# A change to a kernel

A Trainium2 kernel in raw Bass. Each change is traced through the code before it is run; then its result is given, and at the end why.

## The inputs

From the reference program:

~~~python
D_MODEL = 1024
BATCH = 1
SEQ = 512
DEPTH = 2
GRID_W = 64
CTX_LEN = 256
N_MIXERS = 4
GROUP_W = D_MODEL // N_MIXERS
MIX_W = N_MIXERS * GROUP_W
HEAD_DIM = 64
N_FOURIER = GROUP_W // HEAD_DIM
N_DIFF = GROUP_W // HEAD_DIM
DIFF_QK = HEAD_DIM // 2
DIFF_V = HEAD_DIM
N_NA = GROUP_W // HEAD_DIM
NA_KH_MAX = 8
NA_KW = 16
N_GMLP = GROUP_W // HEAD_DIM
CHUNK = 128
D_FF = 2816
CONV_W = 3
ROPE_BASE = 10000.0
Q_BLOCK = 128
EPS = 1e-6
IN_W = GROUP_W + 3 * GROUP_W + 3 * GROUP_W + 2 * GROUP_W
A_HEADS = 8
A_KV_HEADS = 2
A_HEAD_DIM = 64
A_WIDTH = A_HEADS * A_HEAD_DIM
IDX_HEADS = 8
IDX_DIM = 32
TOPK_MAX = 256
ROPE_THETA = 500000.0
ROPE_FRACTION = 4
SC_WIDTH = 512
SC_CONV = 3
RW_HEADS = 8
RW_HEAD_DIM = 64
RW_WIDTH = RW_HEADS * RW_HEAD_DIM
RW_W_LORA = 64
RW_A_LORA = 64
RW_G_LORA = 128
RW_IN = 3 * RW_WIDTH + RW_W_LORA + RW_A_LORA + RW_G_LORA
RW_GN_EPS = 64e-5
N_BRANCH = 3
BRANCH_WIDTH = 512
FFN_CONV = 3
RMS_EPS = 1e-6
POS_OFFSET_MAX = 4096
N_IN = sum(IN_SIZES)
def setup_inputs(seed=0):
    out = dict(first_inputs(seed))
    for name, value in second_inputs(seed + 1).items():
        if name != "x":
            out[name + "_2"] = value
    return out
def setup_inputs(seed=0):
    import zlib
    import numpy as np
    out = dict(_drawn_inputs(seed))
    spreads = {}
    factors = {'g_mix': 4.42,
     'g_ffn': 3.213,
     'diff_qn': 8.0,
     'diff_kn': 8.0,
     'diff_subln': 19.977,
     'na_qn': 8.0,
     'na_kn': 8.0,
     'na_rpb': 44.782,
     'gmlp_norm': 7.207,
     'gmlp_b': 7.324,
     'ffn_conv_b': 3.436,
     'b_gate_2': 7.65,
     'rw_k_k_2': 197.639,
     'rw_ln_w_2': 40.448,
     'rw_ln_b_2': 36.51,
     'norm_ffn_2': 13.396,
     'norm_final_2': 23.195,
     'norm_mix_2': 2.927,
     'rw_r_k_2': 3.626}
    for name, (base, spread) in spreads.items():
        noise = np.random.default_rng([zlib.crc32(name.encode()), seed]).standard_normal(out[name].shape)
        drawn = base * np.exp(spread * noise) if base else spread * noise
        out[name] = jnp.asarray(drawn.astype(out[name].dtype))
    for name, factor in factors.items():
        out[name] = (out[name] * factor).astype(out[name].dtype)
    return out
~~~

## The kernel

This version passes the check below. Parts that the changes do not touch are left out, as marked.

~~~python
from contextlib import ExitStack
import math
import numpy as np
import concourse.bass as bass
from concourse import mybir
F32 = mybir.dt.float32
F32R = mybir.dt.float32r
I32 = mybir.dt.int32
ALU = mybir.AluOpType
ACT = mybir.ActivationFunctionType
AX = mybir.AxisListType.X
MUL, ADD, SUB, MAXO, MINO = ALU.mult, ALU.add, ALU.subtract, ALU.max, ALU.min
# ... lines 13 to 34 left out
def constant_columns():
# ... lines 36 to 56 left out
    parts["cos1"] = np.tile(np.cos(ang).T.astype(np.float32), (8, 1))
    sin = np.sin(ang).T.astype(np.float32)
# ... lines 59 to 72 left out
    at, cols = {}, 0
    for k, v in parts.items():
        at[k] = (cols, v.shape[1])
# ... lines 76 to 103 left out
    def at(self, *point):
        return self.sem, self.value[point] if Counting.over else self.value.get(point, 0)
# ... lines 106 to 117 left out
def program(nc, d):
    ctx = ExitStack()
    with ctx:
# ... lines 121 to 206 left out
        mod_v, lam_v, u_v, hs_v, pw_v, lin_v, head_v, rot_v, loc_v, soft_v, wt_v, sub_v, wlo_v, split_v, res_v, ffn_v, rope_v, idx_v, rw_v, gate_v = (
            signal(n) for n in ("mod_v", "lam_v", "u_v", "hs_v", "pw_v", "lin_v", "head_v", "rot_v", "loc_v", "soft_v", "wt_v", "sub_v",
                                "wlo_v", "split_v", "res_v", "ffn_v", "rope_v", "idx_v", "rw_v", "gate_v"))
        silu_g, sq_g, qm_g, tb_g, loc_g, wlo_g, split_g, ffn_g, rw_g, gate_g, diag_g = (
            signal(n) for n in ("silu_g", "sq_g", "qm_g", "tb_g", "loc_g", "wlo_g", "split_g", "ffn_g", "rw_g", "gate_g", "diag_g"))
        def pipeline(units, beside=None):
            flight = []
            for u in [*units] + [None] * 8:
                for g in list(flight):
                    if next(g, None) is None:
                        flight.remove(g)
                if u is not None and next(u, None) is not None:
                    flight.append(u)
                if beside is not None:
                    next(beside, None)
# ... lines 222 to 410 left out
        def vector_lam(e, w, l):
            lv = lamv[:, 128 * l:128 * l + 128].rearrange("p (a b c) -> p a b c", a=2, b=2)
# ... lines 413 to 416 left out
            e.tensor_tensor(l2, lv[:, :, 0, :], lv[:, :, 1, :], MUL).then_inc(*lam_v.up(l, "prod"))
# ... lines 418 to 511 left out
        def unit_of(l, kind, j=0):
            return next(p for p, u in enumerate(proj_units(l)) if u[0] == kind and u[2] == j)
# ... lines 514 to 963 left out
        def vector_attend(e, w, l):
# ... lines 965 to 1002 left out
            def item(it):
                if it[0] == "stat":
# ... lines 1005 to 1010 left out
                    e.tensor_scalar(rs[:, a:b, :], rs[:, a:b, :], 1 / 64, None, MUL).then_inc(*loc_v.up(l, "mean", a))
# ... lines 1012 to 1060 left out
        def scalar_attend(e, w, l):
# ... lines 1062 to 1100 left out
            def item(it):
                if it[0] == "stat":
                    a, b = it[1][0], it[1][-1] + 1
                    w.wait_ge(loc_v.at(l, "mean", a))
# ... lines 1105 to 1291 left out
        def tensor_fed(e, w, L, n, out, pieces, ready, order=None):
# ... lines 1293 to 1302 left out
        def tensor_fed_two(e, w, L, n, outs, pieces, high_ready, low_ready_, order=None):
# ... lines 1304 to 1328 left out
        def y_made(l, k):
            last = len(att_units(l)) - 1
            own = {0: [loc_v.at(l, "fp", p, 0, "out") for p in range(2 - l)], 1: [loc_v.at(l, "fp", p, 1, "out") for p in range(2 - l)],
# ... lines 1332 to 1334 left out
            return [*own[k], *own[6], *own[7], pv_a.at(l, last)]
# ... lines 1336 to 1403 left out
        def vector_ffn_norm(e, w, L):
# ... lines 1405 to 1408 left out
            def plain(k):
                for i, (X, c, m, s) in enumerate(segs_of(L)):
# ... lines 1411 to 1413 left out
                    e.scalar_tensor_tensor(out=f_plain(L, k)[:, c:c + m], in0=X[:, k, :], scalar=GF[:, k, s:s + 1] if L < 2 else
# ... lines 1415 to 1469 left out
        def view_of(L, what, x, y):
            return next(n for a, b, n in ffn_steps(L) if (a, b) == (what, x)) + y
# ... lines 1472 to 1476 left out
        def act_free(L, i):
# ... lines 1478 to 1480 left out
            c = next(c for c, (a, b) in enumerate(chunks_of(width(L))) if a <= i - size < b)
# ... lines 1482 to 1516 left out
        def tensor_ffn(e, w, L, beside):
# ... lines 1518 to 1522 left out
            for what, x, n in ffn_steps(L):
                if what == "up":
                    def pieces(k):
                        return [(FHn[:, k, c:c + m], FLn[:, k, c:c + m], c) for c, m in cols_of(L)]
                    if x == 0:
                        next(beside, None)
# ... lines 1529 to 1533 left out
                        next(beside, None)
                        continue
                    for j in range(2):
                        next(beside, None)
# ... lines 1538 to 1556 left out
        def scalar_ffn(e, w, L, beside):
# ... lines 1558 to 1560 left out
            for what, x, n in ffn_steps(L):
# ... lines 1562 to 1567 left out
                for j in range(2):
                    if L == 0 or j == 0:
                        next(beside, None)
# ... lines 1571 to 1589 left out
        def vector_ffn(e, w, L, beside):
            N = width(L)
            for what, x, n in ffn_steps(L):
                if what == "down":
                    lastc = x == len(chunks_of(N)) - 1
                    for jj in range(8):
                        vector_feed(e, w, L, n + jj + 3)
                        pr = ffn_psum(L, "down", x, jj)
                        for i, (X, c, m, s) in enumerate(segs_of(L)):
                            w.wait_ge(fed.at(L, n + jj))
                            point = (L, "ffn", jj, i) if lastc else (L, "ffn", x, jj, i)
                            if L < 2:
                                e.scalar_tensor_tensor(out=X[:, jj, :], in0=pr[:, c:c + m], scalar=mods(L)[0][:, 40 + jj, s:s + 1],
                                                       in1=X[:, jj, :], op0=MUL, op1=ADD).then_inc(*res_v.up(*point))
                            else:
                                e.tensor_tensor(X[:, jj, :], X[:, jj, :], pr[:, c:c + m], ADD).then_inc(*res_v.up(*point))
                    continue
                for j in range(2):
                    if L == 0 or j == 0:
                        next(beside, None)
# ... lines 1610 to 1818 left out
        def units_at(s):
            first = next(i for i, x in enumerate(PLAN2) if x[2] == 0)
# ... lines 1821 to 2007 left out
            e.tensor_scalar(MB[:, 0, 0:128], C("tri"), -1.0, None, MUL).then_inc(*idx_v.up(L, "mb", 0))
            for s, (sc, acc, _, halves, rounds, sel) in enumerate(PLAN2):
                u, t, v = units_at(s)
                before = units_at(s - 1)[0]
                if u is not None:
                    masked(u)
                for qi, it in rounds:
                    largest(qi, it)
                if before is not None:
                    w.wait_ge(soft_a.at(L, before, "exp", 1))
                    e.reciprocal(stat2(before)[2], stat2(before)[1]).then_inc(*soft_v.up(L, before, "inv"))
                for y in PLAN2[s - 1][3] if s else ():
                    if y % 6 == 3:
                        taps(y // 6)
                if sel:
                    selection(sel)
                if t is not None and ATT2[t][0] == 3:
                    w.wait_ge(turn_mm.at(L, t, 0), pv_mm.at(L, t - 2))
                    e.tensor_copy(weights2(t, 0), bank(4)).then_inc(*wt_v.up(L, t, 0))
        def gpsimd_attend2(e, w, L):
            def gated(x):
                ft, nm = conv_of(x)
                cu, u = conv_bufs(ft)
                if nm == 0:
                    w.wait_ge(idx_a.at(L, "conv", x), idx_a.at(L, "conv", x - 1))
                    e.tensor_tensor(cu, cu, u, MUL).then_inc(*qm_g.up(L, "prod", ft))
                elif nm == 1:
                    y = Y2[:, 4 + ft, :]
                    w.wait_ge(idx_a.at(L, "conv", x), idx_v.at(L, "tap0", ft))
                    e.tensor_tensor(y, y, u, MUL).then_inc(*qm_g.up(L, "yb", ft))
            for s, (sc, acc, _, halves, _, _) in enumerate(PLAN2):
                u, t, v = units_at(s)
                if sc and sc[1] == 0:
                    qi = sc[0]
                    w.wait_ge(*([idx_mm.at(L, "acc", qi - 1)] if qi > 1 else
                                [lin_v.at(L, "wi"), rot_v.at(L, P_VALUES - 1, "out"), rot_v.at(L, P_VALUES - 2, "out")]))
                    e.tensor_tensor(DI, C("ident").rearrange("p (o c) -> p o c", o=1).to_broadcast([P, 8, 128]),
                                    WI[:, qi, :].rearrange("p (h o) -> p h o", o=1).to_broadcast([P, 8, 128]), MUL).then_inc(*qm_g.up(L, "di", qi))
                for y in halves:
                    if y % 2:
                        gated(y // 2)
                    else:
                        gpsimd_feed(e, w, L, F_CONV + 2 + y // 2)
        def attended(L):
            return [pv_a.at(L, len(ATT2) - 1), qm_g.at(L, "yb", 3)]
        LW, LG = C("cos1"), C("sin1")
        omu, oka = tiny[:, 0:14], tiny[:, 14:18]
        def cells(o, n=512):
            return ar[:, B0 + o:B0 + o + n]
        R, KF, VV, KN, AA, LL, GT = (cells(512 * i) for i in range(7))
        GG, BON = [cells(512 * i) for i in (7, 8)], [cells(512 * i) for i in (9, 10)]
        at, bt, kt, rt = (cells(512 * i) for i in range(11, 15))
        def mats(o):
            return cells(o).rearrange("p (z c) -> p z c", z=8)
        def paired(o):
            return cells(o, 1024).rearrange("p (z x c) -> p z x c", z=8, x=2)
        AW, BR = paired(7680), paired(8704)
        atk, W1, btk, RBT = AW[:, :, 0, :], AW[:, :, 1, :], BR[:, :, 0, :], BR[:, :, 1, :]
        ktk, vtk, AT, RKT, XS, Mt, Nt = (mats(9728 + 512 * i) for i in range(7))
        MN = cells(9728 + 512 * 5, 1024).rearrange("p (x z c) -> p z x c", x=2, z=8)
        T2 = cells(13312, 1024).rearrange("p (x z c) -> p x z c", x=2, z=8)
        TM, TTM = T2[:, 0, :, :], T2[:, 1, :, :]
        OFF = cells(14336, 2560).rearrange("p (v z c) -> p v z c", v=5, z=8)
        AKT, DT, EG = Mt, XS, AT
        TLW, TSQ, TLP, TGI, TU, TYT, TYC = ((hcf[:, 512 * i:512 * i + 512] if i < 4 else xcf[:, 512 * i - 2048:512 * i - 1536]) for i in range(7))
        def many(name, n=8):
            return C(name).rearrange("p (o c) -> p o c", o=1).to_broadcast([P, n, 64])
        def by(ap, n=64):
            return ap.rearrange("p (z c) -> p z c", c=n)
# ... lines 2077 to 2084 stand in the diff
            for again in range(2):
                turn = 0
                for name, n in BACK:
                    turn += n == 2 and turn % 2
                    b = turn % 6
                    at_[name] = (b, sorted({last.get(b + i, (0, "")) for i in range(n)}, key=str))
                    for i in range(n):
                        last[b + i] = (again, name)
                    turn += n
            return {name: (b, [(again - 1, x) for again, x in before]) for name, (b, before) in at_.items()}
        BACK_BANK = back_banks()
        def front_bank(name, pp=1):
            return bank({"k": 4, "r": 5}[name]) if pp == 0 and name in ("k", "r") else bank(FRONT_BANK[name])
        def back_ps(name, n=1):
            b = BACK_BANK[name][0]
            return ps[:, b:b + n, :].rearrange("p b c -> p (b c)")
        def split_ps(name):
            b = BACK_BANK[name][0]
            return ps[:, b:b + 2, 0:256].rearrange("p x (t c) -> p t x c", t=4)
        def back_taken(L, pp, name):
            if name[0] in ("X", "S") or name[:3] == "tok" or name == "W1":
                return [rw_a.at(L, pp, *name) if name[0] == "X" else rw_v.at(L, pp, *name) if name[0] == "S" else rw_a.at(L, pp, name)]
            if name == "MN":
                return [rw_a.at(L, pp, "M"), rw_v.at(L, pp, "N")]
            if name in ("mean", "var"):
                if pp == 0:
                    return back_free(L, 0, name)
                return [rw_a.at(L, pp - 1, "ln") if name == "var" else rw_v.at(L, pp - 1, "yd")]
            last = {"AT": "TTM0", "DP": "P", "Y": "y0", "YS": "yT"}
            return [rw_v.at(L, pp, *name) if name[0] == "T" and name != "TM" else rw_v.at(L, pp, last[name] if name in last else name)]
        def back_free(L, pp, name):
            out = []
            for before, x in BACK_BANK[name][1]:
                out += back_taken(L, pp + before, x) if pp + before >= 0 else [*attended(L), rw_v.at(L, 0, "K"), rw_v.at(L, 0, "R")]
            return out
        def tensor_finish(e, w, L, pp):
            def free(name):
                return back_free(L, pp + 1, name) if pp < 3 else [rw_v.at(L, pp, "yT")]
            def out(name):
                return back_ps(name) if pp < 3 else bank(0 if name == "mean" else 2)
            w.wait_ge(*free("mean"), rw_v.at(L, pp, "yT"))
            e.matmul(out("mean"), C("b64"), TYT, start=True, stop=True).then_inc(*rw_mm.up(L, pp, "mean"))
            yield 1
            w.wait_ge(*free("var"), rw_a.at(L, pp, "yc"))
            e.matmul(out("var"), C("b64"), TYC, start=True, stop=True).then_inc(*rw_mm.up(L, pp, "var"))
            yield 1
        def scalar_finish(e, w, L, pp):
            w.wait_ge(rw_v.at(L, pp, "yd"), *([rw_v.at(L, pp - 1, "yn")] if pp else []))
            e.activation(TYC, TYT, ACT.Square).then_inc(*rw_a.up(L, pp, "yc"))
            yield 1
            if pp >= 2:
                table(e, LOG_EXP)
            w.wait_ge(rw_mm.at(L, pp, "var"))
            e.activation(TYC, back_ps("var") if pp < 3 else bank(2), ACT.Ln, bias=C("e64")).then_inc(*rw_a.up(L, pp, "ln"))
            w.wait_ge(rw_a.at(L, pp, "ln"))
            e.activation(TYC, TYC, ACT.Exp, scale=-0.5).then_inc(*rw_a.up(L, pp, "rstd"))
            yield 1
        def vector_finish(e, w, L, pp):
            f = 4 * (L - 2) + pp
            w.wait_ge(rw_mm.at(L, pp, "mean"), rw_v.at(L, pp, "yT"))
            e.tensor_tensor(TYT, TYT, back_ps("mean") if pp < 3 else bank(0), SUB).then_inc(*rw_v.up(L, pp, "yd"))
            yield 1
            yield 1
            w.wait_ge(rw_a.at(L, pp, "rstd"))
            e.tensor_tensor(TYT, TYT, TYC, MUL).then_inc(*rw_v.up(L, pp, "yn"))
            w.wait_ge(rw_v.at(L, pp, "yn"))
            e.tensor_scalar(TYT, TYT, vc("rw_ln_w_2", f), vc("rw_ln_b_2", f), MUL, ADD).then_inc(*rw_v.up(L, pp, "yl"))
            yield 1
# ... lines 2153 to 2157 left out
        def interleaved(front, back, last=iter(())):
            for _ in front(0):
                pass
            for pp in range(4):
                b, f = back(pp), front(pp + 1) if pp < 3 else last
                next(b)
                for _ in b:
                    next(f, None)
# ... lines 2166 to 2169 left out
        def tensor_rwkv(e, w, L):
# ... lines 2171 to 2184 left out
            def front(pp):
# ... lines 2186 to 2189 left out
                w.wait_ge(rw_v.at(L, pp - 1, "G") if pp else rw_v.at(L, "lw"), (in_lora, 16 * (L - 1)), rw_a.at(L, "tanh"))
                e.matmul(front_bank("w"), lora[0:64, c:c + 128], LW[0:64, :], start=True, stop=True).then_inc(*rw_mm.up(L, pp, "w"))
                w.wait_ge(rw_v.at(L, pp - 1, "bonus") if pp else rw_v.at(L, "lg"))
                e.matmul(front_bank("a"), lora[64:128, c:c + 128], LW[64:128, :], start=True, stop=True).then_inc(*rw_mm.up(L, pp, "a"))
                yield 1
                for q in range(4) if pp else ():
                    w.wait_ge(rw_a.at(L, pp, "lw"))
                    quarter(q, pp, "k")
                    if q < 3:
                        yield 1
                yield 1
                if pp:
                    w.wait_ge(rw_a.at(L, pp, "AA"))
                for q in range(4):
                    quarter(q, pp, "r")
                    if q == 2 + (pp == 0):
                        w.wait_ge(rw_a.at(L, pp, "AA"), rw_v.at(L, pp, "K"), rw_g.at(L, pp, "sq"))
                        e.matmul(front_bank("sq"), C("b64"), TSQ, start=True, stop=True).then_inc(*rw_mm.up(L, pp, "sq"))
                    if q < 3:
                        yield 1
                yield 1
                w.wait_ge(rw_v.at(L, pp, "sq"))
                for q in range(4):
                    quarter(q, pp, "v")
                    if q < 3:
                        yield 1
                yield 1
                w.wait_ge(rw_v.at(L, pp, "R"), rw_v.at(L, pp, "bon"))
                e.matmul(front_bank("bon"), C("b64"), BON[pp % 2], start=True, stop=True).then_inc(*rw_mm.up(L, pp, "bon"))
                yield 1
                w.wait_ge(rw_v.at(L, pp, "V"), rw_a.at(L, "sig"))
                e.matmul(front_bank("g"), lora[:, 512 + c:512 + c + 128], LG, start=True, stop=True).then_inc(*rw_mm.up(L, pp, "g"))
            def back(pp):
                UNITS = [(t, hh, s) for t in range(4) for hh in range(2) for s in range(2)]
                def rows(s):
                    return slice(64 * s, 64 * s + 64)
                def gram(name, a, b, *ready):
                    pr = back_ps(name, 2)
                    w.wait_ge(*back_free(L, pp, name), *ready)
                    for t, hh, s in UNITS:
                        c, o = 128 * t + 64 * s, 512 * hh + 64 * t
                        mm = e.matmul(pr[rows(s), o:o + 64], a[rows(hh), c:c + 64], b[rows(hh), c:c + 64], start=True, stop=True)
                    mm.then_inc(*rw_mm.up(L, pp, name))
                at_, bt_, kt_, rt_ = (rw_v.at(L, pp, x) for x in ("at", "bt", "kt", "rt"))
                gram("TM", at, bt, at_, bt_)
                gram("AT", bt, at)
                for name, src, ready in (("tok0", at, at_), ("tok1", bt, bt_), ("tok2", kt, kt_), ("tok3", VV, rw_v.at(L, pp, "V"))):
                    pr = back_ps(name)
                    w.wait_ge(*back_free(L, pp, name), ready)
                    for t in range(4):
                        mm = e.transpose(pr[:, t * 128:t * 128 + 128], src[:, t * 128:t * 128 + 128], C("ident"))
                    mm.then_inc(*rw_mm.up(L, pp, name))
                gram("AK", kt, at, kt_)
                yield 1
                fin = tensor_finish(e, w, L, pp - 1) if pp else iter(())
                for lv in range(1, 6):
                    for h in range(2):
                        pr = back_ps(("X", lv, h))
                        w.wait_ge(*back_free(L, pp, ("X", lv, h)), rw_g.at(L, pp, "off", lv) if lv > 1 else rw_v.at(L, pp, "off1"),
                                  rw_v.at(L, pp, "T", lv - 1, h) if lv > 1 else rw_g.at(L, pp, "TM"))
                        for z in range(4 * h, 4 * h + 4):
                            for s in range(2):
                                mm = e.matmul(pr[rows(s), (z % 4) * 64:(z % 4) * 64 + 64], OFF[rows(s), lv - 1, z, :], TM[rows(s), z, :],
                                              start=True, stop=True)
                        mm.then_inc(*rw_mm.up(L, pp, "X", lv, h))
                    if lv == 1:
                        pr = back_ps("W1")
                        w.wait_ge(*back_free(L, pp, "W1"), rw_v.at(L, pp, "AK"), rw_a.at(L, pp, "tok3"))
                        for t, hh, s in UNITS:
# ... lines 2259 to 2266 stand in the diff
                                  rw_v.at(L, pp, "T", lv - 1, h) if lv > 1 else rw_v.at(L, pp, "TTM"))
                        for z in range(4 * h, 4 * h + 4):
                            c = (z % 4) * 64
                            if lv < 5:
                                for s in range(2):
                                    e.matmul(pr[rows(s), c:c + 64], TTM[rows(s), z, :], XS[rows(s), z, :], start=True, stop=True)
                            for s in range(2):
                                mm = e.matmul(pr[rows(s), 256 + c:256 + c + 64], XS[rows(s), z, :], TTM[rows(s), z, :], start=True, stop=True)
                        mm.then_inc(*rw_mm.up(L, pp, "T", lv, h))
# ... lines 2276 to 2281 stand in the diff
                for t, hh, s in UNITS:
                    z = 2 * t + hh
                    mm = e.matmul(pr[rows(s), z * 128:z * 128 + 128], TTM[rows(s), z, :], AW[rows(s), z, :, :].rearrange("p x c -> p (x c)"),
                                  start=True, stop=True)
                mm.then_inc(*rw_mm.up(L, pp, "MN"))
                yield 1
                pr = back_ps("DP", 2)
                w.wait_ge(*back_free(L, pp, "DP"), rw_a.at(L, pp, "M"), rw_v.at(L, pp, "N"), rw_a.at(L, pp, "tok1"), rw_v.at(L, pp, "RB"))
                for t, hh, s in UNITS:
                    o, z = 512 * s + 128 * t, 2 * t + hh
                    mm = e.matmul(pr[rows(hh), o:o + 128], Mt[rows(s), z, :], BR[rows(s), z, :, :].rearrange("p x c -> p (x c)"),
                                  start=True, stop=True)
                mm.then_inc(*rw_mm.up(L, pp, "DP"))
                pr = back_ps("E", 2)
                w.wait_ge(*back_free(L, pp, "E"), rw_a.at(L, pp, "tok2"))
                for t, hh, s in UNITS:
                    o, z = 512 * s + 64 * t, 2 * t + hh
                    e.matmul(pr[rows(hh), o:o + 64], btk[rows(s), z, :], Nt[rows(s), z, :], start=True, stop=False)
                    mm = e.matmul(pr[rows(hh), o:o + 64], ktk[rows(s), z, :], vtk[rows(s), z, :], start=False, stop=True)
                mm.then_inc(*rw_mm.up(L, pp, "E"))
                yield 1
                for c in range(1, 7):
                    w.wait_ge(*back_free(L, pp, ("S", c)), rw_v.at(L, pp, "DT"), rw_v.at(L, pp, "S", c - 1) if c > 1 else rw_v.at(L, pp, "E"))
                    for hh in range(2):
                        mm = e.matmul(back_ps(("S", c))[rows(hh), 0:64], DT[rows(hh), c, :], EG[rows(hh), c - 1, :], start=True, stop=True)
                    mm.then_inc(*rw_mm.up(L, pp, "S", c))
                    yield 1
                pr = back_ps("Y", 2)
                w.wait_ge(*back_free(L, pp, "Y"), rw_v.at(L, pp, "RK"))
                for t, hh, s in UNITS:
                    c, z = 512 * s + 64 * t, 2 * t + hh
                    o = pr[rows(hh), c:c + 64]
                    e.matmul(o, vtk[rows(s), z, :], RKT[rows(s), z, :], start=True, stop=False)
                    mm = e.matmul(o, Nt[rows(s), z, :], RBT[rows(s), z, :], start=False, stop=True)
                mm.then_inc(*rw_mm.up(L, pp, "Y"))
                w.wait_ge(*back_free(L, pp, "YS"))
                for c in range(1, 8):
                    w.wait_ge(rw_v.at(L, pp, "S", c - 1) if c > 1 else rw_v.at(L, pp, "E"), rw_v.at(L, pp, "P"))
                    for hh in range(2):
                        mm = e.matmul(back_ps("YS")[rows(hh), c * 64:c * 64 + 64], EG[rows(hh), c - 1, :], rt[rows(hh), c * 64:c * 64 + 64],
                                      start=True, stop=True)
                mm.then_inc(*rw_mm.up(L, pp, "YS"))
            interleaved(front, back, tensor_gates0(e, w, L))
        def scalar_rwkv(e, w, L):
            l = L - 2
            def shifted(name, dst, src, f, *ready):
                w.wait_ge(*ready, rw_v.at(L, "omu"))
                e.activation(dst, src, ACT.Copy, scale=omu[:, f:f + 1]).then_inc(*rw_a.up(*name))
            F = L
            table(e, SIGMOID)
            scalar_feed(e, w, F, F_PAIR)
            shifted((L, "lw"), LW, bank(6), 12, fed.at(L, F_LORA))
            shifted((L, "lg"), LG, bank(7), 13, fed.at(L, F_LORA + 1))
            w.wait_ge(rw_v.at(L, "lw"))
            e.activation(LW[0:64, :], LW[0:64, :], ACT.Tanh).then_inc(*rw_a.up(L, "tanh"))
            w.wait_ge(rw_v.at(L, "lg"))
            e.activation(LG, LG, ACT.Sigmoid).then_inc(*rw_a.up(L, "sig"))
            for n in (1, 2):
                scalar_feed(e, w, F, F_PAIR + n)
            def keys(pp):
                shifted((L, pp, "K"), KF, front_bank("k", pp), 4 + pp, fed.at(L, pair_view(pp, "k")),
                        *([rw_v.at(L, pp - 1, "bon"), rw_v.at(L, pp - 1, "kt")] if pp else []))
                if pp:
                    scalar_feed(e, w, F, pair_view(pp + 1, "k"))
            def front(pp):
                if pp:
                    table(e, SIGMOID)
                else:
# ... lines 2350 to 2386 left out
            def back(pp):
# ... lines 2388 to 2393 left out
                fin = scalar_finish(e, w, L, pp - 1) if pp else iter(())
                for lv in range(1, 6):
                    for h in range(2):
                        w.wait_ge(rw_mm.at(L, pp, "X", lv, h))
                        if lv > 1:
                            w.wait_ge(rw_mm.at(L, pp, "T", lv - 1, h))
                        e.activation(XS[:, 4 * h:4 * h + 4, :], by(back_ps(("X", lv, h))[:, 0:256]), ACT.Copy).then_inc(*rw_a.up(L, pp, "X", lv, h))
                    if lv == 1:
                        w.wait_ge(rw_mm.at(L, pp, "W1"))
                        e.activation(W1, by(back_ps("W1")), ACT.Copy).then_inc(*rw_a.up(L, pp, "W1"))
                    next(fin, None)
# ... lines 2405 to 2413 left out
        def vector_rwkv(e, w, L):
# ... lines 2415 to 2430 left out
                e.tensor_scalar(KN, KF, vc("rw_k_k_2", 4 * l + pp), None, MUL).then_inc(*rw_v.up(L, pp, "KN"))
            def front(pp):
                if pp == 0:
                    keys(0)
                yield 1
                w.wait_ge(rw_a.at(L, pp, "lw"))
                if pp:
                    w.wait_ge(rw_a.at(L, pp - 1, "GT"), rw_a.at(L, pp - 1, "gi"))
                e.tensor_tensor_scan(LL, C("reset"), TLW, 0.0, MUL, ADD).then_inc(*rw_v.up(L, pp, "L"))
                mine(L, pp, "L")
                if pp:
                    w.wait_ge(rw_v.at(L, pp - 1, "at"))
                e.tensor_tensor(TLP, LL, TLW, SUB).then_inc(*rw_v.up(L, pp, "lp"))
                yield 1
                w.wait_ge(rw_a.at(L, pp, "AA"), rw_v.at(L, "oka"))
                e.tensor_scalar(TU, AA, vc("rw_k_a_2", 4 * l + pp), oka[:, pp:pp + 1], MUL, ADD).then_inc(*rw_v.up(L, pp, "u"))
                yield 1
                yield 1
                yield 1
                if pp:
                    keys(pp)
                yield 1
                mine(L, pp, "u")
                e.tensor_tensor(KF, KF, TU, MUL).then_inc(*rw_v.up(L, pp, "kf"))
                yield 1
                yield 1
                w.wait_ge(rw_mm.at(L, pp, "sq"))
                e.tensor_scalar(TSQ, front_bank("sq"), 64.0, 1e-24, MUL, MAXO).then_inc(*rw_v.up(L, pp, "sq"))
                yield 1
                shifted((L, pp, "R"), R, front_bank("r", pp), pp)
                yield 1
                w.wait_ge(rw_a.at(L, pp, "isq"))
                e.tensor_tensor(KN, KN, TSQ, MUL).then_inc(*rw_v.up(L, pp, "kk"))
                mine(L, pp, "kk")
                w.wait_ge(rw_a.at(L, pp, "gp"), *([rw_mm.at(L, pp - 1, "RK")] if pp else []))
                e.scalar_tensor_tensor(out=at, in0=KN, scalar=-1.0, in1=TLP, op0=MUL, op1=MUL).then_inc(*rw_v.up(L, pp, "at"))
                yield 1
                mine(L, pp, "R")
                e.scalar_tensor_tensor(out=BON[pp % 2], in0=R, scalar=vc("rw_r_k_2", 4 * l + pp), in1=KF, op0=MUL, op1=MUL).then_inc(*rw_v.up(L, pp, "bon"))
                e.tensor_tensor(bt, KN, AA, MUL).then_inc(*rw_v.up(L, pp, "b"))
                mine(L, pp, "b")
                w.wait_ge(rw_a.at(L, pp, "gi"))
                e.tensor_tensor(bt, bt, TGI, MUL).then_inc(*rw_v.up(L, pp, "bt"))
                yield 1
                e.tensor_tensor(kt, KF, TGI, MUL).then_inc(*rw_v.up(L, pp, "kt"))
                yield 1
                shifted((L, pp, "V"), VV, front_bank("v"), 8 + pp)
                yield 1
                w.wait_ge(rw_mm.at(L, pp, "bon"))
                mine(L, pp, "V")
                e.scalar_tensor_tensor(out=BON[pp % 2], in0=front_bank("bon"), scalar=64.0, in1=VV, op0=MUL, op1=MUL).then_inc(*rw_v.up(L, pp, "bonus"))
                yield 1
                w.wait_ge(rw_mm.at(L, pp, "g"))
                e.tensor_copy(GG[pp % 2], front_bank("g")).then_inc(*rw_v.up(L, pp, "G"))
            def back(pp):
                def masked(name, dst, mask, event=None):
                    w.wait_ge(rw_mm.at(L, pp, name))
                    e.tensor_tensor(dst.rearrange("p (t x) c -> p t x c", x=2), split_ps(name),
                                    C(mask).rearrange("p (t x c) -> p t x c", t=1, x=1).to_broadcast([P, 4, 2, 64]), MUL).then_inc(*rw_v.up(L, pp, event or name))
                masked("TM", TM, "l0")
                masked("AT", AT, "su")
                masked("AT", OFF[:, 0, :, :], "u1", "off1")
                masked("AT", TTM, "u0", "TTM0")
                mine(L, pp, "TTM0")
                e.tensor_tensor(TTM, TTM, many("id2"), ADD).then_inc(*rw_v.up(L, pp, "TTM"))
                masked("AK", AKT, "su")
                w.wait_ge(rw_a.at(L, pp, "GT"))
                e.tensor_tensor(rt, R, GT, MUL).then_inc(*rw_v.up(L, pp, "rt"))
# ... lines 2499 to 2506 stand in the diff
                        mine(*((L, pp, "T", lv - 1, h) if lv > 1 else (L, pp, "TTM")))
                        if lv < 5:
                            e.tensor_tensor(T2[:, :, hf, :], T2[:, :, hf, :], pr.rearrange("p (x z c) -> p x z c", x=2, z=4),
                                            ADD).then_inc(*rw_v.up(L, pp, "T", lv, h))
                        else:
                            e.tensor_tensor(TTM[:, hf, :], TTM[:, hf, :], by(pr[:, 256:512]), ADD).then_inc(*rw_v.up(L, pp, "T", lv, h))
# ... lines 2513 to 2518 stand in the diff
                yield 1
                ge = GT.rearrange("p (c x) -> p c x", x=64)[:, :, 63:64]
                w.wait_ge(rw_mm.at(L, pp, "DP"))
                dp = back_ps("DP", 2).rearrange("p (s t x c) -> p t s x c", s=2, t=4, x=2)
                e.tensor_tensor(DT.rearrange("p (t s) c -> p t s c", s=2), dp[:, :, :, 0, :],
                                C("id2").rearrange("p (t x c) -> p t x c", t=1, x=1).to_broadcast([P, 4, 2, 64]), ADD).then_inc(*rw_v.up(L, pp, "DT"))
                w.wait_ge(rw_mm.at(L, pp, "E"), rw_g.at(L, pp, "off", 5))
                e.tensor_tensor(EG.rearrange("p (t s) c -> p t s c", s=2), split_ps("E"),
                                ge.rearrange("p (t s) x -> p t s x", s=2).to_broadcast([P, 4, 2, 64]), MUL).then_inc(*rw_v.up(L, pp, "E"))
                rt4 = rt.rearrange("p (t s c) -> p t s c", t=4, s=2)
                e.tensor_tensor(rt4, rt4, dp[:, :, :, 1, :], ADD).then_inc(*rw_v.up(L, pp, "P"))
                yield 1
                for c in range(1, 7):
                    w.wait_ge(rw_mm.at(L, pp, "S", c))
                    mine(L, pp, "E")
                    e.scalar_tensor_tensor(out=EG[:, c, :], in0=back_ps(("S", c))[:, 0:64], scalar=GT[:, c * 64 + 63:c * 64 + 64], in1=EG[:, c, :],
                                           op0=MUL, op1=ADD).then_inc(*rw_v.up(L, pp, "S", c))
                    yield 1
                w.wait_ge(rw_mm.at(L, pp, "Y"))
                e.tensor_copy(TYT.rearrange("p (t s c) -> p t s c", t=4, s=2), split_ps("Y")).then_inc(*rw_v.up(L, pp, "y0"))
                w.wait_ge(rw_mm.at(L, pp, "YS"))
                mine(L, pp, "y0")
                e.tensor_tensor(TYT[:, 64:512], TYT[:, 64:512], back_ps("YS")[:, 64:512], ADD).then_inc(*rw_v.up(L, pp, "yT"))
            interleaved(front, back)
        def gpsimd_rwkv(e, w, L):
            F = L
            for n in range(3):
                gpsimd_feed(e, w, F, F_PAIR + n)
            def front(pp):
                for _ in range(5):
                    yield 1
                if pp:
                    gpsimd_feed(e, w, F, pair_view(pp + 1, "k"))
                w.wait_ge(rw_v.at(L, pp, "KN"), *([rw_v.at(L, pp - 1, "kk")] if pp else []))
                e.tensor_tensor(TSQ, KN, KN, MUL).then_inc(*rw_g.up(L, pp, "sq"))
                if pp == 0:
                    gpsimd_feed(e, w, F, pair_view(1, "k"))
                for _ in range(4):
                    yield 1
                gpsimd_feed(e, w, F, pair_view(pp + 1, "r"))
                for _ in range(4):
                    yield 1
                gpsimd_feed(e, w, F, pair_view(pp + 1, "v"))
            def back(pp):
                w.wait_ge(rw_v.at(L, pp, "TM"))
                e.tensor_tensor(TM, TM, many("id2"), ADD).then_inc(*rw_g.up(L, pp, "TM"))
                w.wait_ge(rw_v.at(L, pp, "AT"))
                for lv in range(2, 6):
                    e.tensor_tensor(OFF[:, lv - 1, :, :], AT, many(f"u{lv}"), MUL).then_inc(*rw_g.up(L, pp, "off", lv))
                yield 1
                for _ in range(18):
                    yield 1
            interleaved(front, back, gpsimd_gates0(e, w, L))
        MIX = region(0, 8)
        GATES0 = (1, 0, 3, 2, 4, 5, 7, 6)
        BESIDE = 5
        MIXED = [("gate", 0, c) for c in GATES0]
        for g in (1, 2):
            for i in range(4):
                MIXED += [(x, g - (x == "up"), 2 * i + j) for x in ("gate", "up") for j in range(2)]
        MIXED += [("up", 2, c) for c in range(8)]
        def mix_view(*which):
            return F_GATE + MIXED.index(which)
        def rwkv_over(L):
            return rw_v.at(L, 3, "o")
        def back_over(L):
            return rw_v.at(L, 3, "yT")
        def gate_buf(t):
            i = t % 11
            return (hcf[:, 512 * i:512 * i + 512] if i < 4 else xcf[:, 512 * i - 2048:512 * i - 1536] if i < 8 else
                    small[:, 512 * i - 4080:512 * i - 3568] if i < 10 else gtmp[:, :])
        def gate_to(g, c):
            return gate_buf(8 * (g - 1) + c) if g else MIX[:, c, :]
        def gate_free(L, g, c):
            t = 8 * (g - 1) + c
# ... lines 2594 to 2600 stand in the diff
            gates = [x[1:] for x in MIXED if x[0] == "gate"]
            i = gates.index((g, c))
            return [gate_a.at(L, "sig", *gates[i - 2])] if i >= 2 else [rw_v.at(L, 3, "G"), rw_v.at(L, 3, "bonus")]
        def up_bank(g, c):
            return 1 + 2 * ((8 * g + c) % 3)
        def b_tile(g, k):
            return (ML[:, k, :], ML[:, 4 + k, :]) if g == 1 else (BH[:, k, :], BL[:, k, :])
        def b_high_by_vector(k):
            return k % 2 == 0
        def low_by_vector2(k):
            return k % 2 == 1
        def b_split(L, g, k):
            return [(gate_v if b_high_by_vector(k) else gate_a).at(L, "bh", g, k), (gate_v if low_by_vector2(k) else gate_g).at(L, "bl", g, k)]
        def b_free(L, g):
            return [rwkv_over(L), fed.at(L, mix_view("up", 0, 7))] if g == 2 else [back_over(L)]
        def splits_at(which):
            return {("gate", 0, 6): 0, ("gate", 1, 4): 1, ("gate", 2, 4): 2}.get(which)
        def tensor_gates0(e, w, L):
            for c in GATES0[0:BESIDE]:
                n = mix_view("gate", 0, c)
                _, wh, wl = weights_of(L, n)
                w.wait_ge(whi_a.at(L, n), low_ready(L, n), *gate_before(L, 0, c))
                for q in range(4):
                    for k in (2 * q, 2 * q + 1):
                        for x, (ww, h) in enumerate(((wh, PXH[:, k, :]), (wh, h2_low(k)[1]), (wl, PXH[:, k, :]))):
                            mm = e.matmul(bank(gate_bank(0, c)), ww[:, k, :], h, start=k == 0 and x == 0, stop=k == 7 and x == 2)
                    if q == 3:
                        mm.then_inc(*fed.up(L, n))
                    yield 1
        def scalar_gate(e, w, L, g, c):
            w.wait_ge(fed.at(L, mix_view("gate", g, c)), *gate_free(L, g, c))
            e.activation(gate_to(g, c), bank(gate_bank(g, c)), ACT.Sigmoid,
                         bias=vc("b_gate_2", 24 * (L - 2) + 8 * g + c)).then_inc(*gate_a.up(L, "sig", g, c))
        def scalar_gates0(e, w, L):
            table(e, SIGMOID)
            for c in GATES0[0:BESIDE]:
                for q in range(4):
                    yield 1
                scalar_gate(e, w, L, 0, c)
                scalar_feed(e, w, L, mix_view("gate", 0, c) + 3)
        def gpsimd_gates0(e, w, L):
            for c in GATES0[0:BESIDE]:
                for q in range(4):
                    yield 1
                gpsimd_feed(e, w, L, mix_view("gate", 0, c) + 3)
        def tensor_mix(e, w, L):
            fin = tensor_finish(e, w, L, 3)
            for which in MIXED[BESIDE:]:
                x, g, c = which
                n = mix_view(*which)
                if x == "gate":
                    w.wait_ge(*gate_before(L, g, c))
                    tensor_fed(e, w, L, n, bank(gate_bank(g, c)), h2_pieces, lambda k: h2_split(L, k))
                    next(fin, None)
                else:
                    t = 8 * g + c
                    w.wait_ge(gate_v.at(L, "up", *divmod(t - 3, 8)) if t >= 3 else back_over(L))
                    tensor_fed(e, w, L, n, bank(up_bank(g, c)), lambda k: [(*b_tile(g, k), 0)], lambda k: b_split(L, g, k))
            for jj in range(8):
                w.wait_ge(res_v.at(L, "out", jj - 3, 0) if jj >= 3 else rwkv_over(L))
                if jj == 0:
                    tensor_keep(e, w, 0, 2)
                    tensor_fed_two(e, w, L, F_OUT, [two(j)[:, 0:512] for j in range(2)], lambda k: [(MH[:, k, :], ML[:, k, :], 0)],
                                   lambda k: [gate_a.at(L, "mh", k)], lambda k: [gate_g.at(L, "ml", k)])
                elif jj > 1:
                    tensor_fed(e, w, L, F_OUT + jj, two(jj % 3)[:, 0:512], lambda k: [(MH[:, k, :], ML[:, k, :], 0)], lambda k: [])
            tensor_sums(e, w, (L, "ffn"), segs_of(L), gate_buf, 8, gate_a.at(L, "sig", 2, 7))
        def scalar_mix(e, w, L):
# ... lines 2669 to 2672 left out
            fin = scalar_finish(e, w, L, 3)
            for which in MIXED[BESIDE:]:
# ... lines 2675 to 2681 left out
                if x == "gate":
                    scalar_gate(e, w, L, g, c)
                    next(fin, None)
# ... lines 2685 to 2692 left out
        def vector_mix(e, w, L):
            fin = vector_finish(e, w, L, 3)
            for which in MIXED[BESIDE:]:
# ... lines 2696 to 2706 left out
                next(fin, None)
# ... lines 2708 to 2842 left out
def arrange(x):
    f = {k: np.asarray(v) for k, v in x.items()}
    out = {}
    def feat(a):
        return np.ascontiguousarray(a.T.reshape(8, P, -1).transpose(1, 0, 2))
# ... lines 2848 to 2853 left out
    out["cond"] = np.stack([f["c"][0].reshape(8, P).T, f["c_ctx"].reshape(8, P).T], 2).reshape(P, 16)
# ... lines 2855 to 2860 left out
    def feats(a):
        return a.reshape(-1, P).T
# ... lines 2863 to 2865 left out
    for n_ in ("diff_qn", "diff_kn", "diff_subln", "na_qn", "na_kn"):
        put(n_, np.tile(f[n_], (1, P // f[n_].shape[1])).T)
# ... lines 2868 to 2920 left out
~~~

## The check

Each version is built for the chip and then run in the instruction-level simulator with its race detector on. The run must end, and the outputs must be finite and agree with the reference within bounds. A version can fail by a data race, a semaphore race, a deadlock, NaN or inf, wrong values, a read of memory that it has not written, or a refusal by the build. The simulator fills memory that was never written with NaN and refuses most reads of bytes that still belong to an earlier tile.

## Change 1, to the kernel above

~~~diff
--- before.py
+++ after.py
@@ -2077,8 +2077,8 @@
         FRONT_BANK = {"w": 6, "a": 7, "k": 6, "r": 7, "sq": 6, "bon": 7, "v": 6, "g": 6}
         def level(lv, x):
             return [((x, lv, h), 1) for h in range(2)]
-        BACK = ([("TM", 2), ("AT", 2)] + [(f"tok{i}", 1) for i in range(4)] + [("AK", 2)] + level(1, "X") + [("W1", 1), ("mean", 1)] + level(1, "T")
-                + [("RB", 2), ("RK", 2)] + level(2, "X") + [("var", 1)] + level(2, "T") + [y for lv in range(3, 6) for x in "XT" for y in level(lv, x)]
+        BACK = ([("TM", 2), ("AT", 2)] + [(f"tok{i}", 1) for i in range(4)] + [("AK", 2)] + level(1, "X") + [("W1", 1)] + level(1, "T")
+                + [("RB", 2), ("RK", 2), ("mean", 1)] + level(2, "X") + level(2, "T") + [("var", 1)] + [y for lv in range(3, 6) for x in "XT" for y in level(lv, x)]
                 + [("MN", 2), ("DP", 2), ("E", 2)] + [(("S", c), 1) for c in range(1, 7)] + [("Y", 2), ("YS", 1)])
         def back_banks():
             at_, last, turn = {}, {}, 0
@@ -2259,8 +2259,6 @@
                             z = 2 * t + hh
                             mm = e.matmul(pr[rows(s), z * 64:z * 64 + 64], AKT[rows(s), z, :], vtk[rows(s), z, :], start=True, stop=True)
                         mm.then_inc(*rw_mm.up(L, pp, "W1"))
-                    next(fin, None)
-                    yield 1
                     for h in range(2):
                         pr = back_ps(("T", lv, h))
                         w.wait_ge(*back_free(L, pp, ("T", lv, h)), rw_a.at(L, pp, "X", lv, h),
@@ -2276,6 +2274,8 @@
                     if lv == 1:
                         gram("RB", bt, rt, rt_)
                         gram("RK", kt, rt)
+                    next(fin, None)
+                    yield 1
                     yield 1
                 pr = back_ps("MN", 2)
                 w.wait_ge(*back_free(L, pp, "MN"), rw_v.at(L, pp, "T", 5, 0), rw_v.at(L, pp, "T", 5, 1), rw_a.at(L, pp, "tok0"), rw_a.at(L, pp, "W1"))
@@ -2499,8 +2499,6 @@
                 yield 1
                 fin = vector_finish(e, w, L, pp - 1) if pp else iter(())
                 for lv in range(1, 6):
-                    next(fin, None)
-                    yield 1
                     for h in range(2):
                         hf, pr = slice(4 * h, 4 * h + 4), back_ps(("T", lv, h))
                         w.wait_ge(rw_mm.at(L, pp, "T", lv, h))
@@ -2513,6 +2511,8 @@
                     if lv == 1:
                         masked("RB", RBT, "iu")
                         masked("RK", RKT, "iu")
+                    next(fin, None)
+                    yield 1
                     yield 1
                 w.wait_ge(rw_mm.at(L, pp, "MN"))
                 e.tensor_copy(MN[:, 4:8, :, :], bank(BACK_BANK["MN"][0] + 1).rearrange("p (z x c) -> p z x c", z=4, x=2)).then_inc(*rw_v.up(L, pp, "N"))
@@ -2594,7 +2594,7 @@
             if g:
                 return [gate_g.at(L, "add", 1 + (t - 11) // 8, (t - 11) % 8)] if t >= 11 else [rwkv_over(L) if t in (5, 6) else back_over(L)]
             own = {0: rw_v.at(L, 3, "rt"), 2: rw_mm.at(L, 3, "tok3"), 5: rw_a.at(L, 3, "GT"), 6: back_over(L)}
-            return [rw_v.at(L, 3, "G"), rw_v.at(L, 2, "o"), *([own[c]] if c in own else [])]
+            return [rw_v.at(L, 3, "G"), *([rw_v.at(L, 2, "o")] if c == 7 else []), *([own[c]] if c in own else [])]
         def gate_bank(g, c):
             return 6 + MIXED.index(("gate", g, c)) % 2
         def gate_before(L, g, c):
~~~

### Trace

1. The hunks in order.
 - `BACK`: "mean" moves from after W1 to after RK, and "var" from before T2 to after T2. All PSUM banks of the rotation from T1 on are dealt again.
 - Tensor back: `next(fin)` and one yield move from between X/W1 and T to the end of the level.
 - Vector back: `next(fin)` and one yield move from the level's start to its end.
 - `gate_free`: the wait on `rw_v.at(L, 2, "o")` stays for c == 7 only.

2. Banks run by hand (b = turn % 6, pairs made even): TM 0-1, AT 2-3, tok0..3 4,5,0,1, AK 2-3, X1 4,5, W1 0, T1 1,2. Turn is then 15, so RB skips to 16: 4-5, then RK 0-1, mean 2, X2 3,4, T2 5,0, var 1, X3 2,3, T3 4,5, X4 0,1, T4 2,3, X5 4,5, T5 0,1, MN 2-3, DP 4-5, E 0-1, S1..6 2,3,4,5,0,1, Y 2-3, YS 4. Every pair has two adjacent banks below 6.

3. Does the tensor queue issue in that order? Level 1 gives X, W1, T, RB, RK, then the first `next(fin)` (mean). Level 2 gives X, T, then the second (var). The order matches `BACK`, so each `back_free` names the true previous owner.

4. Are the new owners' releases right? mean on bank 2 waits for `rw_v` T(1,1). X3,0 on bank 2 waits for `rw_v.at(L, pp - 1, "yd")`, the reader of mean. var on bank 1 waits for `rw_v` RK. X4,1 on bank 1 waits for `rw_a.at(L, pp - 1, "ln")`, the reader of var. For pp 0, where no finish runs, `back_taken` falls through to T(1,1) and RK. The Trainium skill's PSUM page makes two engines on one bank and quadrant an error; these waits keep them apart by bank.

5. Can level 1 lock? Scalar copies X1 and W1, then its first finish step waits on yd. Vector reaches yd after T1, RB and RK. Tensor T1 needs `rw_a` X1, already ahead on scalar. RB needs banks 4,5 back from X1. RK needs W1 (scalar, earlier) and T(1,0) (vector, earlier). mean needs T(1,1). None needs a scalar instruction behind the Square, so the chain runs.

6. Level 2: var waits for `rw_a` "yc", issued by scalar at level 1. Scalar's Ln waits for var, issued after T2, which needs scalar's X2 copies, placed before its `next(fin)`. Vector's third step (yn) waits for rstd at the end of level 3. X4,1 needs ln from scalar's level 2. No cycle appears.

7. Do the front pieces stay aligned? Both edited loops still give two yields per level, ten in all, and gpsimd's 1 + 18 is untouched. Tensor and vector pieces 0 and 1 now follow T1 and precede level 2. Scalar's yields stand in lines left out (2405 to 2413), but its finish call after X and W1 is printed; T needs nothing from scalar after X.

8. Could front(pp + 1) overwrite `BON` or `GG` of the same parity before "o" of pp - 1 reads them? A fourth vector finish step formerly ran at level 4's start, after six front pieces; now it runs at level 4's end, again after six. Its order against the pieces is unchanged. The body of "o" is left out.

9. Was the removed wait guarding anything else? `own` places R, VV, LL and GT at c = 0, 2, 5, 6, consistent with `MIX` lying on `cells(512 * i)`; c = 7 is then `GG[0]`, read by "o" for pp 2, and keeps its wait. KF, KN and AA have vector reads before G; gpsimd's read of KN precedes sq, which precedes G. R has rt, VV has tok3, LL has scalar's own GT.

10. Would the old wait have stuck? The first gate stands in scalar piece 4, by level 3, while "o" would follow vector T4, which needs scalar X4 later. The removal takes that cycle away; c = 7 is not in `GATES0[0:BESIDE]` = 1,0,3,2,4, so its wait falls in `scalar_mix`, after back(3).

11. Semaphore counts come through `up` and `at` under names, so reordered events shift both sides. TYT and TYC keep explicit waits on yd, yc and rstd.

12. Forecast: no fault was found. The riskiest new access is X3,0 writing bank 2 after mean, closed by `rw_v.at(L, pp - 1, "yd")`; next is the gate writes without "o", closed by G and `own`. The residual risk is in the lines left out.

Verdict before the run: it passes the check (chance of passing: 86 in 100).

### Result

The version passed the check. It also gave the right result on a Trainium2 chip.

## Why change 1 passed

A near version deadlocked:

~~~text
DeadlockException: Deadlock detected!
simulate(): machine quiescent with 61 timeline(s) still parked — deadlock:
  core 0 I-15157: parked on SemWait { wait: SyncWait { sync_type: semaphore, id: 157, ant_name: Some("s_rw_a"), wait_mode: sem_ge_imm, wait_value: Some(113), wait_reg: None }, receive_overhead_ns: 29 }
  core 0 I-28309: parked on SemWait { wait: SyncWait { sync_type: semaphore, id: 138, ant_name: Some("s_rw_mm"), wait_mode: sem_ge_imm, wait_value: Some(174), wait_reg: None }, receive_overhead_ns: 7 }
[cut]
~~~

From that version to this one:

~~~diff
--- before.py
+++ after.py
@@ -2595,5 +2595,5 @@
                 return [gate_g.at(L, "add", 1 + (t - 11) // 8, (t - 11) % 8)] if t >= 11 else [rwkv_over(L) if t in (5, 6) else back_over(L)]
             own = {0: rw_v.at(L, 3, "rt"), 2: rw_mm.at(L, 3, "tok3"), 5: rw_a.at(L, 3, "GT"), 6: back_over(L)}
-            return [rw_v.at(L, 3, "G"), rw_v.at(L, 2, "o"), *([own[c]] if c in own else [])]
+            return [rw_v.at(L, 3, "G"), *([rw_v.at(L, 2, "o")] if c == 7 else []), *([own[c]] if c in own else [])]
         def gate_bank(g, c):
             return 6 + MIXED.index(("gate", g, c)) % 2
~~~

The change most easily breaks in the scalar queue. `vector_finish` is now stepped after the T work of each level, so its fourth step, likely the one that produces `rw_v` "o" (body left out), follows vector's level 4. There vector waits on `w.wait_ge(rw_mm.at(L, pp, "T", lv, h))`; tensor's T waits on `rw_a.at(L, pp, "X", lv, h)`, which scalar raises. At pp 3 scalar is beside its gates: after four yields `scalar_gates0` calls `scalar_gate` for c = 1, around level 3 and ahead of the level 4 copies.

In the near version `gate_free` made that gate wait for `rw_v.at(L, 2, "o")`. Gate waits for "o", "o" for T4, T4 for X4, and X4 stands behind the gate. The message shows waits on `s_rw_a` (113) and `s_rw_mm` (174); these are likely tensor waiting for X and vector waiting for T, though it names neither engine nor point and is cut.

The only differing line keeps "o" for `c == 7`. The first five of `GATES0` are 1, 0, 3, 2, 4, so c = 7 is reached only in `scalar_mix`. It alone lies on a buffer that "o" for pp 2 reads: `GG[0]` is `cells(512 * 7)`, the buffer for pp 2. That a queue cannot pass its blocked head is the strict FIFO rule the skill's PSUM page gives for ScalarE and VectorE.

The trace in hindsight. The forecast was right. Step 10 decided it and found the cycle that the near version's message fits; step 9 gave the reason the wait could go.

Step 1 is false in "All PSUM banks of the rotation from T1 on are dealt again" as a list of alterations: recounted, RB (4-5), RK (0-1), T2 (5, 0) and everything from MN on keep their banks. T1, mean, var, X2, X3, T3, X4, T4, X5 and T5 move.

The bank table of step 2 recounts correctly. Steps 7, 8 and 10 rested on left-out scalar yields and the left-out "o" body; step 9 also on the unseen `region` and the unseen reader of LL. The pass settles that no deadlock or detected race arises there; the chip run gave right values.

To carry over. When work that raises an event is moved later on one in-order queue, follow every waiter of that event on the other queues and check that nothing the moved work now depends on stands behind that wait.
